# A change to a kernel

A Trainium2 kernel in raw Bass. Each change is traced through the code before it is run; then its result is given, and at the end why.

## The inputs

From the reference program:

~~~python
D_MODEL = 1024
BATCH = 1
SEQ = 256
DEPTH = 2
HEAD_DIM = 64
N_MIX_HEADS = 12
SWA_KV_HEADS = 3
SWA_WINDOW = 128
DIL_GROUPS = ((128, 1), (512, 4), (2048, 16))
DIL_HEADS = 4
MAX_DIL = 16
N_MEM = 256
MEM_HEADS = 4
BLOCK = 128
N_BUCKETS = 32
MAX_DISTANCE = 2048
D_FF = 3584
N_EXPERTS = 8
TOP_K = 2
EPS = 1e-5
NEG = -1e30
SWA_IN = N_MIX_HEADS * HEAD_DIM + 2 * SWA_KV_HEADS * HEAD_DIM + MEM_HEADS * HEAD_DIM
DIL_IN = len(DIL_GROUPS) * 3 * DIL_HEADS * HEAD_DIM + MEM_HEADS * HEAD_DIM
SWA_CAT = N_MIX_HEADS * HEAD_DIM + MEM_HEADS * HEAD_DIM
DIL_CAT = DIL_HEADS * HEAD_DIM + MEM_HEADS * HEAD_DIM
kernel_name = "hybrid_swa_sink_dilated_moe_trunk"
_drawn_inputs = setup_inputs
def setup_inputs(seed: int = 0) -> dict:
    key = jax.random.key(seed)
    ks = iter(jax.random.split(key, 32))
    f32 = jnp.float32
    n_even, n_odd = (DEPTH + 1) // 2, DEPTH // 2
    def nrm(shape, scale):
        return jax.random.normal(next(ks), shape, f32) * scale
    def gain(shape):
        return 1.0 + nrm(shape, 0.02)
    d = D_MODEL
    return {
        "x": nrm((BATCH, SEQ, d), 1.0),
        "mem": nrm((BATCH, N_MEM, d), 1.0),
        "rel_bias_table": nrm((N_BUCKETS, N_MIX_HEADS), 0.2),
        "mem_norm": gain((d,)),
        "norm_mix": gain((DEPTH, d)),
        "norm_ffn": gain((DEPTH, d)),
        "final_norm": gain((d,)),
        "swa_w_in": nrm((n_even, d, SWA_IN), d ** -0.5),
        "swa_sinks": nrm((n_even, N_MIX_HEADS), 0.5),
        "swa_w_mem_kv": nrm((n_even, d, 2 * MEM_HEADS * HEAD_DIM), d ** -0.5),
        "swa_w_out": nrm((n_even, SWA_CAT, d), SWA_CAT ** -0.5),
        "dil_w_in": nrm((n_odd, d, DIL_IN), d ** -0.5),
        "dil_w_mem_kv": nrm((n_odd, d, 2 * MEM_HEADS * HEAD_DIM), d ** -0.5),
        "dil_w_out": nrm((n_odd, DIL_CAT, d), DIL_CAT ** -0.5),
        "ffn_gate": nrm((n_even, d, D_FF), d ** -0.5),
        "ffn_up": nrm((n_even, d, D_FF), d ** -0.5),
        "ffn_down": nrm((n_even, D_FF, d), D_FF ** -0.5),
        "router": nrm((n_odd, d, N_EXPERTS), d ** -0.5),
        "moe_gate": nrm((n_odd, N_EXPERTS, d, D_FF), d ** -0.5),
        "moe_up": nrm((n_odd, N_EXPERTS, d, D_FF), d ** -0.5),
        "moe_down": nrm((n_odd, N_EXPERTS, D_FF, d), D_FF ** -0.5),
    }
def setup_inputs(seed=0):
    import zlib
    import numpy as np
    out = dict(_drawn_inputs(seed))
    spreads = {}
    factors = {'mem_norm': 6.672,
     'norm_mix': 5.164,
     'final_norm': 7.513,
     'swa_sinks': 6.37,
     'norm_ffn': 3.579}
    for name, (base, spread) in spreads.items():
        noise = np.random.default_rng([zlib.crc32(name.encode()), seed]).standard_normal(out[name].shape)
        drawn = base * np.exp(spread * noise) if base else spread * noise
        out[name] = __import__('jax').numpy.asarray(drawn.astype(out[name].dtype))
    for name, factor in factors.items():
        out[name] = (out[name] * factor).astype(out[name].dtype)
    return out
~~~

## The kernel

This version passes the check below. Parts that the changes do not touch are left out, as marked.

~~~python
from contextlib import ExitStack
import numpy as np
import concourse.bass as bass
from concourse import mybir
F32 = mybir.dt.float32
F32R = mybir.dt.float32r
I32 = mybir.dt.int32
ACT = mybir.ActivationFunctionType
ALU = mybir.AluOpType
AX = mybir.AxisListType
P = 128
D = 1024
SEQ = 256
TILES = SEQ // P
KT = D // P
DFF = 3584
FCH = 512
STEPS = DFF // FCH
FT = FCH // P
NE = 8
HD = 64
NH = 12
MH = 4
ITEMS = NH + MH
NEG = -1e30
LOWEST = -3e38
EPS = 1e-5
RAW = 6
CUT = 3
UNIT = 2048
SWA_IN = 1408
DIL_IN = 2560
MAX_OVER = (2 * SEQ) // (P + 1)
JOBS = NE + MAX_OVER
COLS = JOBS + 1
RLEN = 3 * P
CHUNKS = (
# ... lines 38 to 43 left out
FFN_UNITS = STEPS * 6
def plan_units():
    first, n, ffn = [], 0, None
    for name, _, rows, _ in CHUNKS:
        if name == "di" and ffn is None:
            ffn, n = n, n + FFN_UNITS
        first.append(n)
        n += rows // 4
    return first, ffn, n
FIRST, FFN0, MOE0 = plan_units()
C_SI, C_SO, C_DI, C_DO = 2, 5, 7, 12
ACT_EV = [sum(CHUNKS[i][0] not in ("so", "do") for i in range(c + 1)) for c in range(len(CHUNKS))]
DVE_EV = [sum(2 if CHUNKS[i][0] in ("so", "do") else 1 for i in range(c + 1)) for c in range(len(CHUNKS))]
TR_BANKS = [4, 4, 4, 4, 4, 2, 4]
TR0 = [sum(TR_BANKS[:i]) for i in range(len(TR_BANKS) + 1)]
T_MEM, T_MIX0, T_CAT0, T_FFN0, T_MIX1, T_CAT1, T_ROUTE = range(7)
XT_FREE = [0, FIRST[C_SI], FIRST[C_SO], FFN0, FIRST[C_DI], FIRST[C_DO]]
EV_MOE = TILES * STEPS
def t5_bucket(dist):
    d = np.maximum(dist, 0)
    ratio = np.maximum(d, 1).astype(np.float32) / np.float32(16)
    large = 16 + (np.log(ratio).astype(np.float32) / np.float32(np.log(2048 / 16)) * 16).astype(np.int32)
    return np.where(d < 16, d, np.minimum(large, 31))
# ... lines 67 to 86 left out
def wait(eng, sem, value):
    if not isinstance(value, int) or value > 0:
        eng.wait_ge(sem, value)
def free(ap, *dims):
    return bass.AP(ap.tensor, ap.offset, [list(ap.ap[0])] + [list(d) for d in dims])
def trunk(nc, x, mem, rel_bias_table, mem_norm, norm_mix, norm_ffn, final_norm, swa_w_in, swa_sinks,
# ... lines 93 to 103 left out
    bias_rows = [nc.dram_tensor(f"bias_rows_{i}", (NH, RLEN), F32, kind="Internal").ap() for i in range(2)]
    ctx = ExitStack()
    with ctx:
        def sb(name, shape, dt=F32, scope=ctx):
            return scope.enter_context(nc.sbuf_tensor(name, shape, dt))
        def sem(name):
            return ctx.enter_context(nc.semaphore(name))
# ... lines 111 to 119 left out
        mats = sb("mats", [P, 5 * P + 80])
        stats = sb("stats", [P, 64])
        ident, anti, before, ones, iota = (mats[:, i * P:(i + 1) * P] for i in range(5))
        tri, eps, expert_no = mats[:, 640:704], mats[:, 704:705], mats[:, 705:713]
# ... lines 124 to 147 left out
            rt = sb("rt", [P, 1024], scope=glu)
            rw = sb("rw", [P, KT, NE], scope=glu)
            pos = sb("pos", [P, TILES, COLS], scope=glu)
            comb = sb("comb", [P, TILES, COLS], scope=glu)
# ... lines 152 to 158 left out
        ps = ctx.enter_context(nc.psum_tensor("ps", [P, 8, 512], F32))
# ... lines 160 to 164 left out
        hi_ready, lo_ready, units_done = sem("hi_ready"), sem("lo_ready"), sem("units_done")
# ... lines 166 to 169 left out
        chunk_done, ev_act, ev_dve, y0_done = sem("chunk_done"), sem("ev_act"), sem("ev_dve"), sem("y0_done")
# ... lines 171 to 186 left out
        yhi_ready, ylo_ready, sc_done, h_added = sem("yhi_ready"), sem("ylo_ready"), sem("sc_done"), sem("h_added")
# ... lines 188 to 196 left out
        def kv(layer, i, t, col):
            src = proj[:, t, col:col + HD] if i < NH else memkv[:, layer, t, col:col + HD]
            return src
        B_U, B_G, B_Y = (0, 1), (2, 3), ((4, 5), (6, 7))
        B_X, B_PUT, B_SC = (6, 7), 3, (1, 3, 6, 7)
        B_LG, B_RANK = (4, 6), 5
        def uses(c, rounds):
            return c // RAW + 1 + rounds
        def token_banks(op, t):
            n = TR_BANKS[op] // TILES
            return [(t * n + i, i) for i in range(n)]
        def part(x3, half, t):
            return x3[:, 4 * half:4 * half + 4, t * P:(t + 1) * P]
        def four(bank):
            return ps[:, bank, :].rearrange("p (k t) -> p k t", k=4)
        K2 = SWA_IN
        def keys_twice(t):
            dst = free(proj[:, t, K2:K2 + 1], (2 * HD, 3), (HD, 2), (1, HD))
            col = 768 - CHUNKS[C_SI + 1][3]
            return dst, free(ps[:, 4 + 2 * ((C_SI + 1) % 2) + t, col:col + 1], (HD, 3), (0, 2), (1, HD))
        def span(c):
            for k, (_, width, rows_, _) in enumerate(CHUNKS):
                if FIRST[k] <= c < FIRST[k] + rows_ // 4:
                    return 4 * width
            return UNIT
        @block.sync
        def _(sp):
            for t in range(TILES):
                sp.dma_start(hn[:, t, :], mem[0, t * P:(t + 1) * P, :]).then_inc(mem_in[t], 16)
            def load(c, rounds, src):
                wait(sp, lo_ready, c + RAW * rounds - RAW + 1)
                dst = raw[:, c % RAW, 0:span(c)].rearrange("p (k f) -> p k f", k=src.shape[-2])
                sp.dma_start(dst, src).then_inc(raw_full[c % RAW], 16)
            def load_chunks(lo, hi):
                for k in range(lo, hi):
                    name, width, rows_, off = CHUNKS[k]
                    for i in range(rows_ // 4):
                        load(FIRST[k] + i, 0, chunk_w[name][:, 4 * i:4 * i + 4, off:off + width])
# ... lines 235 to 249 left out
            load_chunks(C_DI, len(CHUNKS))
            def load_expert(job, e):
                for i in range(4):
                    load(MOE0 + i, STEPS * job, moe_in[i // 2][:, bass.ds(e, 1), i % 2 * 4:i % 2 * 4 + 4, 0:FCH])
# ... lines 254 to 277 left out
            def load_gain(k):
                if k >= 2:
                    pool.wait_ge(hn_done, 2 * (k - 2) + 2)
                pool.dma_start(gain[:, k % 2, :], bass.AP(gains[k].tensor, gains[k].offset, [[0, P], [1, D]]))\
                    .then_inc(gain_in[k % 2], 16)
# ... lines 283 to 290 left out
            def load_bias(layer):
                b = bias_rows[layer]
                for n in range(3):
                    src = bass.AP(b.tensor, b.offset + 4 * n * RLEN, [[1, P], [RLEN, 4], [1, SEQ]])
                    pool.dma_start(bias[:, 4 * n:4 * n + 4, :], src).then_inc(bias_in, 16)
# ... lines 296 to 305 left out
        def _(act):
            act.dma_start(mats[:, :], index_mats).then_inc(const_in, 16)
            nxt = [0]
            preloads = [0]
            def cut(c, rounds):
                act.wait_ge(raw_full[c % RAW], 16 * uses(c, rounds))
                wait(act, units_done, c + RAW * rounds - CUT + 1)
                act.activation(whi[:, c % CUT, 0:span(c)], raw[:, c % RAW, 0:span(c)], ACT.Copy).then_inc(hi_ready, 1)
            def cut_upto(n):
                while nxt[0] < n:
                    cut(nxt[0], 0)
                    nxt[0] += 1
            def preload(func):
                column = 48 + preloads[0]
                preloads[0] += 1
                act.activation(stats[:, column:column + 1], eps, func)
            def norm_root(k, t, src):
                scratch = h if k == 0 else hn
                act.activation(scratch[:, t, :], src[:, t, :], ACT.Square,
                               accum_out=ssq[:, 2 * k + t:2 * k + t + 1]).then_inc(sq_done, 1)
                act.wait_ge(sq_done, 2 * k + t + 1)
                act.activation(std[:, 2 * k + t:2 * k + t + 1], ssq[:, 2 * k + t:2 * k + t + 1], ACT.Sqrt, bias=eps,
                               scale=1.0 / D).then_inc(std_done, 1)
            def xT_hi(op, t):
                if (op, t) != (T_MIX0, 0):
                    wait(act, units_done, XT_FREE[op])
                for b, half in token_banks(op, t):
                    act.wait_ge(tr_done, TR0[op] + b + 1)
                    act.activation(part(xhi, half, t), four(b), ACT.Copy).then_inc(xhi_ready, 1)
            def chunk_out(c, dst):
                cut_upto(FIRST[c] + CHUNKS[c][2] // 4 + 2)
                act.wait_ge(chunk_done, c + 1)
                if c == C_SI + 1:
                    act.activation(*keys_twice(0), ACT.Copy)
                act.activation(dst, ps[:, 4 + 2 * (c % 2), 0:CHUNKS[c][1]], ACT.Copy).then_inc(ev_act, 1)
# ... lines 341 to 364 left out
            def glu_silu(t, ev, signal, value):
                act.wait_ge(signal, value)
                act.activation(silu[:, t, :], ps[:, B_G[t], :], ACT.Silu).then_inc(silu_ready, 1)
            def glu_thi(t, ev, unit):
                act.wait_ge(t_done, ev + 1)
                wait(act, units_done, unit)
                act.activation(thi[:, :, t * P:(t + 1) * P], ps[:, B_G[t], :].rearrange("p (k t) -> p k t", k=FT),
                               ACT.Copy).then_inc(thi_ready, 1)
# ... lines 373 to 452 left out
            act.wait_ge(top_in, 1)
            act.activation(rt[:, 160:176], rt[:, 160:176], ACT.Exp).then_inc(top_exp, 1)
            preload(ACT.Silu)
            def gather_hi(q):
                for b in range(2):
                    act.wait_ge(gx_done, 2 * q + b + 1)
                    act.activation(xhi[:, 4 * b:4 * b + 4, 0:P], four(B_X[b]), ACT.Copy).then_inc(gxhi, 1)
            def gather_put(q):
                act.wait_ge(put_done, q + 1)
                act.activation(put_next[:, :], ps[:, B_PUT, 0:SEQ], ACT.Copy).then_inc(put_out, 1)
                act.activation(gate_next[:, :], ps[:, B_PUT, SEQ:SEQ + 1], ACT.Copy).then_inc(put_out, 1)
            def y_hi(prev):
                act.wait_ge(units_done, prev * FFN_UNITS + FFN_UNITS + MOE0)
                for b in range(2):
                    act.activation(yhi[:, b * 512:(b + 1) * 512], ps[:, B_Y[0][b], :], ACT.Copy, scale=gate[:, 0:1])\
                        .then_inc(yhi_ready, 1)
            def expert(prev=None, final=False):
                first = prev is None
                job = 0 if first else prev + 1
                r = job * STEPS
                if first:
                    for i in range(3, 6):
                        cut(MOE0 + i, 0)
                    gather_put(0)
                else:
                    for i in range(2):
                        cut(MOE0 + i, r)
                    y_hi(prev)
                    for i in range(2, 6):
                        cut(MOE0 + i, r)
                glu_silu(0, r + EV_MOE, units_done, r * 6 + MOE0 + 4)
                if not first:
                    act.wait_ge(sc_done, 4 * prev + 4)
                act.wait_ge(put_out, 2 * job + 2)
                act.activation(put[:, :], put_next[:, :], ACT.Copy).then_inc(put_now, 1)
                act.activation(gate[:, :], gate_next[:, :], ACT.Copy).then_inc(put_now, 1)
                glu_thi(0, r + EV_MOE, r * 6 + MOE0 + 4)
                with act.Fori(1, STEPS) as s:
                    rs = s + job * STEPS
                    for i in range(4):
                        cut(MOE0 + i, rs)
                    glu_silu(0, rs + EV_MOE, units_done, rs * 6 + MOE0 + 2)
                    for i in range(2):
                        cut(MOE0 + 4 + i, rs)
                    glu_thi(0, rs + EV_MOE, rs * 6 + MOE0 + 4)
                if not final:
                    gather_hi(job + 1)
                    gather_put(job + 1)
# ... lines 501 to 513 left out
        def _(dve):
            nxt = [0]
            chain = [0]
            def link(ins):
                chain[0] += 1
                ins.then_inc(dve_chain, 1)
                dve.wait_ge(dve_chain, chain[0])
            def cut(c, rounds):
                dve.wait_ge(hi_ready, c + RAW * rounds + 1)
                n = span(c)
                dve.tensor_tensor(wlo[:, c % CUT, 0:n], raw[:, c % RAW, 0:n], whi[:, c % CUT, 0:n].bitcast(F32),
                                  ALU.subtract).then_inc(lo_ready, 1)
            def cut_upto(n):
                while nxt[0] < n:
                    cut(nxt[0], 0)
                    nxt[0] += 1
            def norm(k, t, src):
                dve.wait_ge(std_done, 2 * k + t + 1)
                dve.reciprocal(rstd[:, 2 * k + t:2 * k + t + 1], std[:, 2 * k + t:2 * k + t + 1]).then_inc(rstd_done, 1)
                dve.wait_ge(rstd_done, 2 * k + t + 1)
                if k == 1:
                    dve.wait_ge(x_gain_in, 16)
                else:
                    dve.wait_ge(gain_in[k % 2], 16 * (k // 2 + 1 - k % 2))
                dve.scalar_tensor_tensor(hn[:, t, :], src[:, t, :], rstd[:, 2 * k + t:2 * k + t + 1],
                                         gain[:, k % 2, :], ALU.mult, ALU.mult).then_inc(hn_done, 1)
            def xT_lo(op, t):
                for b, half in token_banks(op, t):
                    dve.wait_ge(xhi_ready, TR0[op] + b + 1)
                    dve.tensor_tensor(part(xlo, half, t), four(b), part(xhi, half, t).bitcast(F32), ALU.subtract)\
                        .then_inc(xlo_ready, 1)
            def chunk_out(c, dst):
                cut_upto(FIRST[c] + CHUNKS[c][2] // 4 + 2)
                dve.wait_ge(units_done, FIRST[c] + CHUNKS[c][2] // 4)
                if c == C_SI + 1:
                    dve.tensor_copy(*keys_twice(1))
                dve.tensor_copy(dst, ps[:, 5 + 2 * (c % 2), 0:CHUNKS[c][1]]).then_inc(ev_dve, 1)
            def chunk_add(c, t):
                cols = slice(CHUNKS[c][3], CHUNKS[c][3] + 512)
                if t == 0:
                    dve.wait_ge(chunk_done, c + 1)
                else:
                    dve.wait_ge(units_done, FIRST[c] + CHUNKS[c][2] // 4)
                dve.tensor_tensor(h[:, t, cols], h[:, t, cols], ps[:, 4 + 2 * (c % 2) + t, :], ALU.add)\
                    .then_inc(ev_dve, 1)
# ... lines 559 to 561 left out
            def attention(layer, factors, weights):
                base = ITEMS * layer
                for n in range(1, ITEMS + 3):
                    i = n - 1
                    if i < ITEMS:
# ... lines 567 to 583 left out
                        dve.tensor_scalar(free(sm[:, 32 + i:33 + i], (16, 2)), free(sm[:, i:i + 1], (16, 2)), -0.125,
                                          None, ALU.mult).then_inc(nm_ready, 1)
                    i = n - 3
                    if 0 <= i < ITEMS:
# ... lines 588 to 601 left out
            def memory_out(layer, t, dst):
                dve.wait_ge(o_done, 4 * (4 * layer + 4))
                dve.tensor_tensor(dst.rearrange("p (i d) -> p i d", i=MH),
                                  ps[:, 7, t * SEQ:(t + 1) * SEQ].rearrange("p (i d) -> p i d", i=MH),
                                  free(sm[:, 108 + 16 * t:109 + 16 * t], (1, MH), (0, HD)), ALU.mult)\
                    .then_inc(cat_done, 1)
            def factors0():
                f = sm[:, 128:152].rearrange("p (q i) -> p q i", q=2)
                es = sm[:, 152:176].rearrange("p (q i) -> p q i", q=2)
                nm2 = sm[:, 176:200].rearrange("p (q i) -> p q i", q=2)
                sink2 = free(sm[:, 256:257], (0, 2), (1, NH))
                dve.wait_ge(sink_in, 16)
                link(dve.tensor_scalar(sm[:, 256:268], sm[:, 496:508], -1.0, None, ALU.mult))
                link(dve.tensor_tensor(nm2, nm[:, :, 0:NH], sink2, ALU.min))
                dve.tensor_tensor(f, nm2, nm[:, :, 0:NH], ALU.subtract)
                dve.tensor_tensor(es, nm2, sink2, ALU.subtract).then_inc(fexp_in, 1)
            def weights0():
                f = sm[:, 128:152].rearrange("p (q i) -> p q i", q=2)
                es = sm[:, 152:176].rearrange("p (q i) -> p q i", q=2)
                tmp = sm[:, 200:224].rearrange("p (q i) -> p q i", q=2)
                dve.wait_ge(fexp_out, 1)
                link(dve.tensor_tensor(tmp, f, den[:, :, 0:NH], ALU.mult))
                link(dve.tensor_tensor(tmp, tmp, es, ALU.add))
                link(dve.reciprocal(tmp, tmp))
                link(dve.tensor_tensor(wts[:, :, 0:NH], f, tmp, ALU.mult))
            def factors1():
                f = sm[:, 128:152].rearrange("p (q g i) -> p q g i", q=2, g=3)
                low = sm[:, 176:184].rearrange("p (q i) -> p q i", q=2)
                link(dve.tensor_tensor(low, nm[:, :, 0:4], nm[:, :, 4:8], ALU.min))
                link(dve.tensor_tensor(low, low, nm[:, :, 8:12], ALU.min))
                for g in range(3):
                    last = dve.tensor_tensor(f[:, :, g, :], low, nm[:, :, 4 * g:4 * g + 4], ALU.subtract)
                last.then_inc(fexp_in, 1)
            def weights1():
# ... lines 636 to 646 left out
                link(last)
            def glu_mul(t, ev):
                dve.wait_ge(silu_ready, ev + 1)
                dve.tensor_tensor(act_h[:, t, :], ps[:, B_U[t], :], silu[:, t, :], ALU.mult).then_inc(act_ready, 1)
            def glu_tlo(t, ev):
                dve.wait_ge(thi_ready, ev + 1)
                dve.tensor_tensor(tlo[:, :, t * P:(t + 1) * P], ps[:, B_G[t], :].rearrange("p (k t) -> p k t", k=FT),
                                  thi[:, :, t * P:(t + 1) * P].bitcast(F32), ALU.subtract).then_inc(tlo_ready, 1)
# ... lines 655 to 704 left out
            def ffn_add(t):
                if t == 0:
                    dve.wait_ge(y0_done, 1)
                else:
                    dve.wait_ge(units_done, FFN0 + FFN_UNITS)
                for b in range(2):
                    dve.tensor_tensor(h[:, t, b * 512:(b + 1) * 512], h[:, t, b * 512:(b + 1) * 512],
                                      ps[:, B_Y[t][b], :], ALU.add).then_inc(ffn_added, 1)
            ffn_add(0)
            norm(3, 0, h)
# ... lines 715 to 741 left out
            def n_lo(t):
                dve.wait_ge(nhi_ready, t + 1)
                dve.tensor_tensor(nlo[:, t, :], hn[:, t, :], nhi[:, t, :].bitcast(F32), ALU.subtract)\
                    .then_inc(nlo_ready, 1)
# ... lines 746 to 759 left out
            link(dve.tensor_tensor(eq.rearrange("p (t c) -> p t c", t=2), eq.rearrange("p (t c) -> p t c", t=2),
                                   free(tri[:, 0:1], (0, 2), (1, 64)), ALU.mult))
            link(dve.tensor_tensor(gt, gt, eq, ALU.add))
            dve.tensor_reduce(top, l3, AX.X, ALU.max)
            link(dve.tensor_reduce(rank, gt.rearrange("p (t f) -> p t f", f=NE), AX.X, ALU.add))
            dve.tensor_scalar(sel, rank, 2.0, None, ALU.is_lt).then_inc(rank_in, 1)
            dve.tensor_tensor(ex, l3, free(top, (1, 2), (0, NE)), ALU.subtract).then_inc(top_in, 1)
            n_lo(1)
            dve.wait_ge(rank_in, 1)
            dve.wait_ge(rank_done, 1)
            p1 = rt[:, 368:384].rearrange("p (t e) -> p t e", t=2)
            over = rt[:, 384:392]
            link(dve.scalar_tensor_tensor(rt[:, 368:384], ps[:, B_RANK, 0:16], 1.0, sel, ALU.add, ALU.mult))
            link(dve.tensor_scalar(pos[:, :, 0:NE], p1, -1.0, None, ALU.add))
            dve.wait_ge(rank_done, 2)
            dve.tensor_copy(rt[:, 576:584], ps[:, B_RANK + 2, 0:NE])
            for t in range(TILES):
                dve.tensor_scalar(pick[:, t, :], iota, pos[:, t, 0:1], None, ALU.is_equal).then_inc(pick_ready, 1)
            def combine_gates():
                dve.wait_ge(top_exp, 1)
                link(dve.tensor_tensor(ex, ex, sel.rearrange("p (t e) -> p t e", t=2), ALU.mult))
                link(dve.tensor_reduce(tot, ex, AX.X, ALU.add))
                link(dve.reciprocal(tot, tot))
                link(dve.tensor_tensor(comb[:, :, 0:NE], ex, free(tot, (1, 2), (0, NE)), ALU.mult))
                dve.tensor_scalar(over, rt[:, 576:584], float(P), None, ALU.is_gt).then_inc(comb_ready, 1)
            def table_of_jobs():
                dve.wait_ge(comb_ready, 1)
                om = rt[:, 400:464].rearrange("p (e f) -> p e f", e=NE)
                link(dve.tensor_tensor(om, free(over, (0, NE), (1, NE)), tri3, ALU.mult))
                link(dve.tensor_reduce(rt[:, 392:400], om, AX.X, ALU.add))
                oh = rt[:, 464:464 + NE * MAX_OVER]
                for o in range(MAX_OVER):
                    last = dve.scalar_tensor_tensor(oh[:, NE * o:NE * o + NE], rt[:, 392:400], float(o), over,
                                                    ALU.is_equal, ALU.mult)
                link(last)
                oh3 = oh.rearrange("p (o e) -> p o e", e=NE)
                pr = rt[:, 512:512 + NE * MAX_OVER].rearrange("p (o e) -> p o e", e=NE)
                red = rt[:, 560:560 + MAX_OVER]
                for t in range(TILES):
                    link(dve.tensor_tensor(pr, oh3, free(rt[:, 368 + 8 * t:369 + 8 * t], (0, MAX_OVER), (1, NE)),
                                           ALU.mult))
                    link(dve.tensor_reduce(red, pr, AX.X, ALU.add))
                    link(dve.tensor_scalar(pos[:, t, NE:JOBS], red, -1.0 - P, None, ALU.add))
                    link(dve.tensor_tensor(pr, oh3, free(comb[:, t, 0:1], (0, MAX_OVER), (1, NE)), ALU.mult))
                    link(dve.tensor_reduce(comb[:, t, NE:JOBS], pr, AX.X, ALU.add))
                link(dve.tensor_tensor(pr, oh3, free(expert_no, (0, MAX_OVER), (1, NE)), ALU.mult))
                dve.tensor_reduce(rt[:, 570:570 + MAX_OVER], pr, AX.X, ALU.add)
                link(dve.tensor_reduce(rt[:, 569:570], over, AX.X, ALU.add))
                link(dve.tensor_scalar(rt[:, 568:569], rt[:, 569:570], NE - 2.0, None, ALU.add))
                dve.tensor_copy(jobs_i[0:1, 0:2 + MAX_OVER], rt[0:1, 568:570 + MAX_OVER]).then_inc(table_ready, 1)
            def build_pick(q):
                wait(dve, put_done, q)
                for t in range(TILES):
                    dve.tensor_scalar(pick[:, t, :], iota, pos[:, t, bass.ds(q, 1)], None, ALU.is_equal)\
                        .then_inc(pick_ready, 1)
            def gather_lo(q):
                for b in range(2):
                    dve.wait_ge(gxhi, 2 * q + b + 1)
                    dve.tensor_tensor(xlo[:, 4 * b:4 * b + 4, 0:P], four(B_X[b]),
                                      xhi[:, 4 * b:4 * b + 4, 0:P].bitcast(F32), ALU.subtract).then_inc(gxlo, 1)
            def y_lo(prev):
                for b in range(2):
                    dve.wait_ge(yhi_ready, 2 * prev + 1 + b)
                    dve.scalar_tensor_tensor(ylo[:, b * 512:(b + 1) * 512], ps[:, B_Y[0][b], :], gate[:, 0:1],
                                             yhi[:, b * 512:(b + 1) * 512].bitcast(F32), ALU.mult, ALU.subtract)\
                        .then_inc(ylo_ready, 1)
            def add_scattered(prev):
                for n in range(4):
                    dve.wait_ge(sc_done, 4 * prev + 1 + n)
                    t, b = n // 2, n % 2
                    dve.tensor_tensor(h[:, t, b * 512:(b + 1) * 512], h[:, t, b * 512:(b + 1) * 512],
                                      ps[:, B_SC[n], :], ALU.add).then_inc(h_added, 1)
            def expert(prev=None, final=False):
                first = prev is None
                job = 0 if first else prev + 1
                r = job * STEPS
                if first:
                    table_of_jobs()
                    for i in range(3, 6):
                        cut(MOE0 + i, 0)
                    glu_mul(0, EV_MOE)
                    build_pick(1)
                else:
                    for i in range(2):
                        cut(MOE0 + i, r)
                    y_lo(prev)
                    if not final:
                        build_pick(job + 1)
                    for i in range(2, 6):
                        cut(MOE0 + i, r)
                    glu_mul(0, r + EV_MOE)
                    add_scattered(prev)
                glu_tlo(0, r + EV_MOE)
                with dve.Fori(1, STEPS) as s:
                    rs = s + job * STEPS
                    for i in range(4):
                        cut(MOE0 + i, rs)
                    glu_mul(0, rs + EV_MOE)
                    for i in range(2):
                        cut(MOE0 + 4 + i, rs)
                    glu_tlo(0, rs + EV_MOE)
                if not final:
                    gather_lo(job + 1)
            cut_upto(MOE0 + 3)
            combine_gates()
            gather_lo(0)
            expert()
            dve.wait_ge(table_ready, 1)
            middle = dve.value_load(jobs_i[0:1, 0:1], min_val=NE - 2, max_val=JOBS - 2)
            with dve.Fori(0, middle) as prev:
                expert(prev)
            expert(middle, True)
            y_lo(middle + 1)
            add_scattered(middle + 1)
            for t in range(TILES):
                norm(5, t, h)
        @block.tensor
        def _(pe):
            def three(dst, ahi, alo, bhi, blo, start, stop):
                pe.matmul(dst, ahi, bhi, start=start, stop=False)
                pe.matmul(dst, ahi, blo, start=False, stop=False)
                return pe.matmul(dst, alo, bhi, start=False, stop=stop)
            def transpose_x(op, t):
                turned = op in (T_CAT0, T_CAT1)
                for b, half in token_banks(op, t):
                    for j in range(4):
                        kt = 4 * half + j
                        dst, src = ps[:, b, j * P:(j + 1) * P], hn[:, t, kt * P:(kt + 1) * P]
                        if turned:
                            last = pe.matmul(dst, src, anti, start=True, stop=True)
                        else:
                            last = pe.transpose(dst, src, ident)
                    last.then_inc(tr_done, 1)
            def norm_transposed(k, op, t):
                pe.wait_ge(hn_done, 2 * k + t + 1)
                transpose_x(op, t)
            def chunk(c, op=None, between=None):
                _, width, rows_, _ = CHUNKS[c]
                if c >= 2:
                    pe.wait_ge(ev_act, ACT_EV[c - 2])
                    pe.wait_ge(ev_dve, DVE_EV[c - 2])
                n_units = rows_ // 4
                if op is None:
                    order = [(i, t) for i in range(n_units) for t in range(TILES)]
                else:
                    order = [(i, t) for t in range(TILES) for i in range(n_units)]
                for step, (i, t) in enumerate(order):
                    u = FIRST[c] + i
                    pe.wait_ge(lo_ready, u + 1)
                    if op is not None:
                        pe.wait_ge(xlo_ready, TR0[op] + t * n_units + i + 1)
                    dst = ps[:, 4 + 2 * (c % 2) + t, 0:width]
                    for j in range(4):
                        kt = 4 * i + j
                        cols = slice(j * width, (j + 1) * width)
                        last = three(dst, xhi[:, kt, t * P:(t + 1) * P], xlo[:, kt, t * P:(t + 1) * P],
                                     whi[:, u % CUT, cols], wlo[:, u % CUT, cols], kt == 0, kt == 4 * n_units - 1)
                    if t == TILES - 1:
                        last.then_inc(units_done, 1)
                    elif i == n_units - 1:
                        last.then_inc(chunk_done, 1)
                    if step == 0 and between is not None:
                        between()
            def attention(layer):
                base = ITEMS * layer
                for n in range(ITEMS + 4):
# ... lines 926 to 961 left out
                    if 0 <= i < ITEMS:
# ... lines 963 to 974 left out
                        last.then_inc(o_done, 1)
            def in_tile(c, rounds, t, bank, half):
                for j in range(4):
                    kt = 4 * half + j
                    cols = slice(j * FCH, (j + 1) * FCH)
                    last = three(ps[:, bank[t], :], xhi[:, kt, t * P:(t + 1) * P], xlo[:, kt, t * P:(t + 1) * P],
                                 whi[:, c % CUT, cols], wlo[:, c % CUT, cols], kt == 0, kt == KT - 1)
                return last
            def unit_in(c, rounds, tiles, bank, half, first_tile_done=None):
                pe.wait_ge(lo_ready, c + RAW * rounds + 1)
                for t in range(tiles):
                    last = in_tile(c, rounds, t, bank, half)
                    if first_tile_done is not None and t == 0:
                        last.then_inc(first_tile_done, 1)
                last.then_inc(units_done, 1)
            def out_tile(c, t, half, final):
                for j in range(2):
                    ft = 2 * half + j
                    for b in range(2):
                        cols = slice(j * D + b * 512, j * D + b * 512 + 512)
                        last = three(ps[:, B_Y[t][b], :], thi[:, ft, t * P:(t + 1) * P],
                                     tlo[:, ft, t * P:(t + 1) * P], whi[:, c % CUT, cols], wlo[:, c % CUT, cols],
                                     False, final and half == 1 and j == 1)
                return last
            def unit_out(c, rounds, tiles, half, final=False):
                pe.wait_ge(lo_ready, c + RAW * rounds + 1)
                for t in range(tiles):
                    last = out_tile(c, t, half, final)
                last.then_inc(units_done, 1)
            def hidden_t(t, ev):
                pe.wait_ge(act_ready, ev + 1)
                for j in range(FT):
                    last = pe.transpose(ps[:, B_G[t], j * P:(j + 1) * P], act_h[:, t, j * P:(j + 1) * P], ident)
                last.then_inc(t_done, 1)
            def products_in(c, rounds, tiles, ev=None):
                for i in range(2):
                    unit_in(c + i, rounds, tiles, B_U, i)
                if ev is not None:
                    pe.wait_ge(tlo_ready, ev)
                unit_in(c + 2, rounds, tiles, B_G, 0)
                unit_in(c + 3, rounds, tiles, B_G, 1, g_done if tiles > 1 else None)
            def clear_y(tiles):
                for t in range(tiles):
                    for b in range(2):
                        pe.matmul(ps[:, B_Y[t][b], :], zero[:, 0:P], zero[:, :], start=True, stop=False)
            pe.wait_ge(const_in, 16)
            for t in range(TILES):
                norm_transposed(0, T_MEM, t)
            chunk(0, T_MEM)
            def x_transposed():
                for t in range(TILES):
                    norm_transposed(1, T_MIX0, t)
            chunk(1, T_MEM, x_transposed)
            chunk(C_SI, T_MIX0)
            pe.wait_ge(onehot_in, 16)
            pe.wait_ge(table_in, 16)
            pe.wait_ge(table_one, 1)
            for g in range(4):
                n = NH if g == 0 else 4
                heads = table[:, 0:NH] if g == 0 else table[:, 4 * g - 4:4 * g]
                last = pe.matmul(ps[0:n, g, 0:RLEN], heads, onehot[:, g, :], start=True, stop=True)
            last.then_inc(rows_mm, 1)
            for c in range(C_SI + 1, C_SO):
# ... lines 1038 to 1042 left out
            def mixed_transposed(layer, op, t):
                pe.wait_ge(cat_done, 2 * layer + t + 1)
                transpose_x(op, t)
# ... lines 1046 to 1064 left out
            with pe.Fori(1, STEPS) as s:
# ... lines 1066 to 1069 left out
                unit_out(FFN0 + 3, s, TILES, 1)
            pe.wait_ge(tlo_ready, EV_MOE)
            for t in range(TILES):
                for i in range(2):
                    u = FFN0 + FFN_UNITS - 2 + i
                    pe.wait_ge(lo_ready, u + 1)
                    last = out_tile(u, t, i, True)
                    if t == 1:
                        last.then_inc(units_done, 1)
# ... lines 1079 to 1096 left out
                        cols = slice(kt * 512, (kt + 1) * 512)
                        last = three(ps[:, 4 + 2 * (c % 2) + t, :], xhi[:, kt, t * P:(t + 1) * P],
                                     xlo[:, kt, t * P:(t + 1) * P], whi[:, u % CUT, cols], wlo[:, u % CUT, cols],
                                     kt == 0, kt == 3)
                    last.then_inc(chunk_done if t == 0 else units_done, 1)
                    if t == 0 and c == C_DO:
                        mixed_transposed(1, T_CAT1, 1)
            pe.wait_ge(rw_in, 16)
            for t in range(TILES):
                norm_transposed(4, T_ROUTE, t)
                for kt in range(KT):
                    if kt % 4 == 0:
                        pe.wait_ge(xtf_ready, 2 * t + kt // 4 + 1)
                    last = pe.matmul(ps[:, B_LG[t], 0:NE], xtf[:, kt, t * P:(t + 1) * P], rw[:, kt, :],
                                     start=kt == 0, stop=kt == KT - 1)
            last.then_inc(logit_done, 1)
            pe.wait_ge(rank_in, 1)
            sel = [rt[:, 336 + NE * t:336 + NE * (t + 1)] for t in range(TILES)]
            pe.matmul(ps[:, B_RANK, 0:NE], before, sel[0], start=True, stop=True)
            pe.matmul(ps[:, B_RANK, NE:2 * NE], ones, sel[0], start=True, stop=False)
            pe.matmul(ps[:, B_RANK, NE:2 * NE], before, sel[1], start=False, stop=True).then_inc(rank_done, 1)
            pe.matmul(ps[:, B_RANK + 2, 0:NE], ones, sel[0], start=True, stop=False)
            pe.matmul(ps[:, B_RANK + 2, 0:NE], ones, sel[1], start=False, stop=True).then_inc(rank_done, 1)
            def gather(q):
                pe.wait_ge(pick_ready, 2 * q + 2)
                for kt in range(KT):
                    dst = ps[:, B_X[kt // 4], kt % 4 * P:(kt % 4 + 1) * P]
                    for n, (t, part) in enumerate([(t, part) for t in range(TILES) for part in (nhi, nlo)]):
                        last = pe.matmul(dst, part[:, t, kt * P:(kt + 1) * P], pick[:, t, :], start=n == 0, stop=n == 3)
                    if kt % 4 == 3:
                        last.then_inc(gx_done, 1)
            def gather_put(q):
                for t in range(TILES):
                    pe.transpose(ps[:, B_PUT, t * P:(t + 1) * P], pick[:, t, :].bitcast(F32), ident)
                pe.wait_ge(comb_ready, 1)
                for t in range(TILES):
                    last = pe.matmul(ps[:, B_PUT, SEQ:SEQ + 1], pick[:, t, :].bitcast(F32), comb[:, t, bass.ds(q, 1)],
                                     start=t == 0, stop=t == 1)
                last.then_inc(put_done, 1)
            def scatter(prev, final=False):
                pe.wait_ge(put_now, 2 * prev + 2)
                pe.wait_ge(ylo_ready, 2 * prev + 2)
                if not final:
                    pe.wait_ge(put_out, 2 * prev + 4)
                for n in range(4):
                    t, b = n // 2, n % 2
                    pe.matmul(ps[:, B_SC[n], :], put[:, t * P:(t + 1) * P], yhi[:, b * 512:(b + 1) * 512],
                              start=True, stop=False)
                    pe.matmul(ps[:, B_SC[n], :], put[:, t * P:(t + 1) * P], ylo[:, b * 512:(b + 1) * 512],
                              start=False, stop=True).then_inc(sc_done, 1)
            def expert(prev=None, final=False):
                first = prev is None
                job = 0 if first else prev + 1
                r = job * STEPS
                if first:
                    for i in range(2):
                        pe.wait_ge(gxlo, i + 1)
                        unit_in(MOE0 + i, 0, 1, B_U, i)
                    for i in range(2):
                        unit_in(MOE0 + 2 + i, 0, 1, B_G, i)
                    gather_put(0)
                else:
                    pe.wait_ge(gxlo, 2 * job + 2)
                    products_in(MOE0, r, 1)
                    scatter(prev)
                clear_y(1)
                hidden_t(0, r + EV_MOE)
                with pe.Fori(1, STEPS) as s:
                    rs = s + job * STEPS
                    products_in(MOE0 - 2, rs, 1, rs + EV_MOE)
                    unit_out(MOE0 + 2, rs, 1, 0)
                    hidden_t(0, rs + EV_MOE)
                    unit_out(MOE0 + 3, rs, 1, 1)
                if not first:
                    pe.wait_ge(h_added, 4 * prev + 4)
                if not final:
                    gather(job + 1)
                    gather_put(job + 1)
                pe.wait_ge(tlo_ready, r + EV_MOE + STEPS)
                for i in range(2):
                    unit_out(MOE0 + FFN_UNITS - 2 + i, r, 1, i, True)
            pe.wait_ge(nlo_ready, 2)
            pe.wait_ge(zero_set, 2)
            gather(0)
            expert()
            pe.wait_ge(table_ready, 1)
            middle = pe.value_load(jobs_i[0:1, 0:1], min_val=NE - 2, max_val=JOBS - 2)
            with pe.Fori(0, middle) as prev:
                expert(prev)
            expert(middle, True)
            scatter(middle + 1, True)
_INS = ["x", "mem", "rel_bias_table", "mem_norm", "norm_mix", "norm_ffn", "final_norm", "swa_w_in", "swa_sinks",
        "swa_w_mem_kv", "swa_w_out", "dil_w_in", "dil_w_mem_kv", "dil_w_out", "ffn_gate", "ffn_up", "ffn_down",
        "router", "moe_gate", "moe_up", "moe_down"]
def kernel(**inputs):
    import concourse.bacc as bacc
    from concourse.bass_utils import run_bass_kernel_spmd
    nc = bacc.Bacc("TRN2", target_bir_lowering=False, num_devices=1)
    index_mats, bias_onehot = shape_constants()
    arrays = {name: np.ascontiguousarray(inputs[name]) for name in _INS}
    arrays["index_mats"], arrays["bias_onehot"] = index_mats, bias_onehot
    args = [nc.dram_tensor(f"in_{name}", a.shape, mybir.dt.from_np(a.dtype), kind="ExternalInput").ap()
            for name, a in arrays.items()]
    out = nc.dram_tensor("out_trunk", (1, SEQ, D), F32, kind="ExternalOutput").ap()
# ... lines 1201 to 1204 left out
~~~

## The check

Each version is built for the chip and then run in the instruction-level simulator with its race detector on. The run must end, and the outputs must be finite and agree with the reference within bounds. A version can fail by a data race, a semaphore race, a deadlock, NaN or inf, wrong values, a read of memory that it has not written, or a refusal by the build. The simulator fills memory that was never written with NaN and refuses most reads of bytes that still belong to an earlier tile. The race detector takes semaphore waits and drains, with what follows from them, as order. Queue order serves between TensorE's matmuls and transposes, except in the row-tile case below; on another engine it does not order a compute instruction's write after an earlier compute instruction's read, whatever the distance. It also counts as data races, when nothing orders them, two engines on one PSUM bank and 32-partition quadrant, reads included; two matmuls from different row tiles of one tiling mode into one bank and quadrant; and two Pool instructions in which different Q7 cores both read or both write the same 16 partitions, the cores being counted from each operand's start partition. A wait on an engine's compute instruction covers its earlier compute instructions. Most reads of SBUF or PSUM bytes last written under another tensor's name are refused, padding included.

## Change 1, to the kernel above

~~~diff
--- before.py
+++ after.py
@@ -793,18 +793,19 @@
                                                     ALU.is_equal, ALU.mult)
                 link(last)
                 oh3 = oh.rearrange("p (o e) -> p o e", e=NE)
-                pr = rt[:, 512:512 + NE * MAX_OVER].rearrange("p (o e) -> p o e", e=NE)
-                red = rt[:, 560:560 + MAX_OVER]
-                for t in range(TILES):
-                    link(dve.tensor_tensor(pr, oh3, free(rt[:, 368 + 8 * t:369 + 8 * t], (0, MAX_OVER), (1, NE)),
-                                           ALU.mult))
-                    link(dve.tensor_reduce(red, pr, AX.X, ALU.add))
-                    link(dve.tensor_scalar(pos[:, t, NE:JOBS], red, -1.0 - P, None, ALU.add))
-                    link(dve.tensor_tensor(pr, oh3, free(comb[:, t, 0:1], (0, MAX_OVER), (1, NE)), ALU.mult))
-                    link(dve.tensor_reduce(comb[:, t, NE:JOBS], pr, AX.X, ALU.add))
-                link(dve.tensor_tensor(pr, oh3, free(expert_no, (0, MAX_OVER), (1, NE)), ALU.mult))
-                dve.tensor_reduce(rt[:, 570:570 + MAX_OVER], pr, AX.X, ALU.add)
+                both = free(oh[:, 0:1], (0, 2), (NE, MAX_OVER), (1, NE))
+                n = NE * MAX_OVER
+                place, gates = (free(rt[:, c:c + 1], (n, 2), (NE, MAX_OVER), (1, NE)) for c in (600, 600 + 2 * n))
+                number = rt[:, 600 + 4 * n:600 + 5 * n].rearrange("p (o e) -> p o e", e=NE)
+                dve.tensor_tensor(place, both, free(rt[:, 368:369], (NE, 2), (0, MAX_OVER), (1, NE)), ALU.mult)
+                dve.tensor_tensor(gates, both, free(comb[:, 0, 0:1], (COLS, 2), (0, MAX_OVER), (1, NE)), ALU.mult)
+                link(dve.tensor_tensor(number, oh3, free(expert_no, (0, MAX_OVER), (1, NE)), ALU.mult))
+                red = rt[:, 560:560 + 2 * MAX_OVER].rearrange("p (t o) -> p t o", t=2)
+                dve.tensor_reduce(red, place, AX.X, ALU.add)
+                dve.tensor_reduce(comb[:, :, NE:JOBS], gates, AX.X, ALU.add)
+                dve.tensor_reduce(rt[:, 570:570 + MAX_OVER], number, AX.X, ALU.add)
                 link(dve.tensor_reduce(rt[:, 569:570], over, AX.X, ALU.add))
+                dve.tensor_scalar(pos[:, :, NE:JOBS], red, -1.0 - P, None, ALU.add)
                 link(dve.tensor_scalar(rt[:, 568:569], rt[:, 569:570], NE - 2.0, None, ALU.add))
                 dve.tensor_copy(jobs_i[0:1, 0:2 + MAX_OVER], rt[0:1, 568:570 + MAX_OVER]).then_inc(table_ready, 1)
             def build_pick(q):
@@ -829,16 +830,26 @@
                     t, b = n // 2, n % 2
                     dve.tensor_tensor(h[:, t, b * 512:(b + 1) * 512], h[:, t, b * 512:(b + 1) * 512],
                                       ps[:, B_SC[n], :], ALU.add).then_inc(h_added, 1)
+            def step(rs, last=False):
+                for i in range(4):
+                    cut(MOE0 + i, rs)
+                glu_mul(0, rs + EV_MOE)
+                cut(MOE0 + 4, rs)
+                if last:
+                    glu_tlo(0, rs + EV_MOE)
+                cut(MOE0 + 5, rs)
+                if not last:
+                    glu_tlo(0, rs + EV_MOE)
             def expert(prev=None, final=False):
                 first = prev is None
                 job = 0 if first else prev + 1
                 r = job * STEPS
                 if first:
-                    table_of_jobs()
                     for i in range(3, 6):
                         cut(MOE0 + i, 0)
                     glu_mul(0, EV_MOE)
                     build_pick(1)
+                    table_of_jobs()
                 else:
                     for i in range(2):
                         cut(MOE0 + i, r)
@@ -850,19 +861,16 @@
                     glu_mul(0, r + EV_MOE)
                     add_scattered(prev)
                 glu_tlo(0, r + EV_MOE)
-                with dve.Fori(1, STEPS) as s:
-                    rs = s + job * STEPS
-                    for i in range(4):
-                        cut(MOE0 + i, rs)
-                    glu_mul(0, rs + EV_MOE)
-                    for i in range(2):
-                        cut(MOE0 + 4 + i, rs)
-                    glu_tlo(0, rs + EV_MOE)
+                with dve.Fori(1, STEPS - 1 if final else STEPS) as s:
+                    step(s + job * STEPS)
+                if final:
+                    step(job * STEPS + STEPS - 1, True)
                 if not final:
                     gather_lo(job + 1)
+            cut_upto(MOE0 + 2)
+            gather_lo(0)
             cut_upto(MOE0 + 3)
             combine_gates()
-            gather_lo(0)
             expert()
             dve.wait_ge(table_ready, 1)
             middle = dve.value_load(jobs_i[0:1, 0:1], min_val=NE - 2, max_val=JOBS - 2)
@@ -879,6 +887,9 @@
                 pe.matmul(dst, ahi, bhi, start=start, stop=False)
                 pe.matmul(dst, ahi, blo, start=False, stop=False)
                 return pe.matmul(dst, alo, bhi, start=False, stop=stop)
+            def keep_warm(bank, n):
+                for _ in range(n):
+                    pe.matmul(ps[:, bank, 0:SEQ], ident, mats[:, 0:SEQ], start=True, stop=True)
             def transpose_x(op, t):
                 turned = op in (T_CAT0, T_CAT1)
                 for b, half in token_banks(op, t):
@@ -1020,6 +1031,7 @@
             pe.wait_ge(const_in, 16)
             for t in range(TILES):
                 norm_transposed(0, T_MEM, t)
+            keep_warm(7, 4)
             chunk(0, T_MEM)
             def x_transposed():
                 for t in range(TILES):
@@ -1103,13 +1115,17 @@
                         mixed_transposed(1, T_CAT1, 1)
             pe.wait_ge(rw_in, 16)
             for t in range(TILES):
+                if t > 0:
+                    keep_warm(B_LG[1], 5)
                 norm_transposed(4, T_ROUTE, t)
+                keep_warm(B_LG[1], 1)
                 for kt in range(KT):
                     if kt % 4 == 0:
                         pe.wait_ge(xtf_ready, 2 * t + kt // 4 + 1)
                     last = pe.matmul(ps[:, B_LG[t], 0:NE], xtf[:, kt, t * P:(t + 1) * P], rw[:, kt, :],
                                      start=kt == 0, stop=kt == KT - 1)
             last.then_inc(logit_done, 1)
+            keep_warm(7, 5)
             pe.wait_ge(rank_in, 1)
             sel = [rt[:, 336 + NE * t:336 + NE * (t + 1)] for t in range(TILES)]
             pe.matmul(ps[:, B_RANK, 0:NE], before, sel[0], start=True, stop=True)
@@ -1135,13 +1151,16 @@
                 last.then_inc(put_done, 1)
             def scatter(prev, final=False):
                 pe.wait_ge(put_now, 2 * prev + 2)
-                pe.wait_ge(ylo_ready, 2 * prev + 2)
                 if not final:
                     pe.wait_ge(put_out, 2 * prev + 4)
+                pe.wait_ge(yhi_ready, 2 * prev + 2)
                 for n in range(4):
                     t, b = n // 2, n % 2
                     pe.matmul(ps[:, B_SC[n], :], put[:, t * P:(t + 1) * P], yhi[:, b * 512:(b + 1) * 512],
                               start=True, stop=False)
+                pe.wait_ge(ylo_ready, 2 * prev + 2)
+                for n in range(4):
+                    t, b = n // 2, n % 2
                     pe.matmul(ps[:, B_SC[n], :], put[:, t * P:(t + 1) * P], ylo[:, b * 512:(b + 1) * 512],
                               start=False, stop=True).then_inc(sc_done, 1)
             def expert(prev=None, final=False):
@@ -1149,6 +1168,9 @@
                 job = 0 if first else prev + 1
                 r = job * STEPS
                 if first:
+                    keep_warm(1, 2)
+                    gather(0)
+                    keep_warm(1, 1)
                     for i in range(2):
                         pe.wait_ge(gxlo, i + 1)
                         unit_in(MOE0 + i, 0, 1, B_U, i)
@@ -1177,7 +1199,6 @@
                     unit_out(MOE0 + FFN_UNITS - 2 + i, r, 1, i, True)
             pe.wait_ge(nlo_ready, 2)
             pe.wait_ge(zero_set, 2)
-            gather(0)
             expert()
             pe.wait_ge(table_ready, 1)
             middle = pe.value_load(jobs_i[0:1, 0:1], min_val=NE - 2, max_val=JOBS - 2)
~~~

### Trace

1. The diff, in order.
 - `table_of_jobs`: the per-tile loop becomes batched operations over `rt[:, 600:720]`, `red` at 560:566, `comb` and `pos`, with fewer `link`s.
 - DVE `step(rs, last)`: in the final job `glu_tlo` goes between cuts 4 and 5 of the last step.
 - First `expert` on DVE: `table_of_jobs()` moves behind `build_pick(1)`.
 - DVE tail: `gather_lo(0)` moves ahead of `cut_upto(MOE0 + 3)` and `combine_gates()`.
 - `keep_warm(bank, n)`: dummy matmuls into bank 7 (start), 6 and 7 (router), and 1 (first expert).
 - `scatter`: the four `yhi` products come first, behind a new `yhi_ready` wait; `ylo_ready` is awaited after them.
 - `gather(0)` moves into the first PE `expert`.

2. Shapes in `table_of_jobs`. MAX_OVER = 512 // 129 = 3, JOBS = 11, COLS = 12, n = 24. `place` is 600:648, `gates` 648:696 and `number` 696:720, inside the 1024 columns. `red` is 560:566 and ends below 568. `both` is (0,2),(8,3),(1,8) over `oh`. The second operands are (8,2),(0,3),(1,8) from 368 and (12,2),(0,3),(1,8) from `comb`. These pick tile t, expert e, the same values as the old loop. All have three free dims, and the Trainium skill's page on DVE scalar operands gives tensor_tensor three 3-D patterns, partitions being counted apart. The reductions end in [P,2,3], [P,2,3] and [P,3], which match `red`, `comb[:, :, 8:11]` and 570:573.

3. Are the dropped links needed? The Trainium skill's VectorE page says a DVE read after a DVE write needs a semaphore. `oh` ends with `link(last)`. `place` and `gates` carry no link, but `link(... number ...)` follows, and a wait on an instruction covers earlier ones, so the three reductions read finished data. `link(dve.tensor_reduce(rt[:, 569:570], ...))` covers `red`, the `comb` columns and 570:573 before `pos` reads `red`. The link on 568 covers `pos` and precedes the `jobs_i` copy, so 568:573 are complete there. `p1` and `comb[:, :, 0:NE]` were linked earlier. Reads and writes on `comb` touch disjoint columns (0:8 against 8:11).

4. Who else might use rt 600:720? Lines 746 to 759 are left out, so the places of `eq` and `gt` are not seen. Their printed users are on DVE, long before, with links after the last reads (`link` on `rank`, then on `p1` and `pos`), so even an overlap would be ordered there.

5. Moving `table_of_jobs` after `build_pick(1)`. `build_pick(1)` needs `pos` column 1, written by the link on `pos[:, :, 0:NE]`, and `put_done` 1. PE gives that in `gather_put(0)`, after `comb_ready`, which `combine_gates()` raises before `expert()`. PE reaches `gather_put(0)` through units MOE0 to MOE0+3, whose cuts are 0..2 earlier and 3 before `glu_mul`. No cycle appears among these.
 Columns 8:10 of `pos` are read only for q >= 8, after the table's links on the same engine. PE reads of `comb` at q >= 8 follow `pick_ready` counts raised after the table. For q = 1, PE waits `pick_ready` 4, now before the table, but column 1 is already written, and PE gets there only after `tlo_ready` counts that follow the table. SP's use of `table_ready` is in left-out lines; DVE's path to the table now needs loads MOE0+3..5 first. Those belong to job 0, but SP's order cannot be seen.

6. `gather_lo(0)` before `combine_gates`. It waits `gxhi` 1 and 2 from ACT, which follow `gx_done`. PE `gather(0)` waits `pick_ready` 2, `nlo_ready` 2 and `zero_set` 2, the first two raised by DVE above this point. ACT's Exp needs `top_in`, raised earlier too. DVE's `cut_upto(MOE0 + 2)` and cut MOE0+2 need ACT cuts with `units_done` at most MOE0, already reached. Nothing in the gather waits on `comb_ready`, so it closes.

7. `step` in the final job. Six trips before were s = 1..6; now `Fori(1, 6)` gives 1..5 and the explicit call takes STEPS - 1 = 6. In that trip ACT does cuts 0..3, silu, cuts 4 and 5, then `glu_thi`. Its cut 5 needs `units_done` MOE0+6rs+3, that is through `unit_out(MOE0 + 2)`; `glu_thi` needs `t_done` and MOE0+6rs+4. PE's `unit_out(MOE0 + 3)` needs lo of cut 3 only. So DVE's `glu_tlo` does not depend on its own cut 5. PE then waits `tlo_ready`, runs unit 40 (cut 4) and unit 41 (cut 5): the order of `lo_ready` counts is unchanged.

8. `keep_warm` operands: `ident` and `mats[:, 0:256]`, both F32 and loaded under `const_in`, which PE awaits first. 256 fp32 columns fit half a bank. At the start, bank 7 is next written by chunk 1 tile 1, whose kt == 0 matmul has start set; TensorE writes land in issue order. T_MEM transposes sit in banks 0..3 and chunk 0 in 4 and 5, so no reader meets bank 7.

9. Router. Bank 6 was last read by `chunk_add(13, 0)` (4 + 2*1 + 0 = 6). The first `keep_warm(6, 1)` follows `pe.wait_ge(hn_done, 9)`. `norm(4, 0)` needs the complete h tile 0, hence that add, and it is on the same engine: covered. A simultaneous `chunk_add(13, 1)` reads bank 7, a different bank. The five matmuls at t = 1 touch bank 6 too, before its logits, which begin with start. `keep_warm(7, 5)` comes after `hn_done` 10, so `chunk_add(13, 1)` is done; DVE then reads logits in 4 and 6, not 7. The rank group in bank 7 starts afresh afterwards, and DVE reads it at `rank_done` 2.

10. Bank 1 in the first expert: its T_ROUTE transpose from tile 0 was copied out before `xtf_ready` 2, which PE awaited. Tiles = 1 keeps `B_U` on bank 0. `gather(0)` still follows `nlo_ready` and `zero_set`, and banks 6 and 7 were read before the second `pick_ready`.

11. `scatter`. Does the delayed `ylo_ready` release something early? For prev = 0 the `yhi` products need `put_now` 2, `put_out` 4 and `yhi_ready` 2; ACT's `y_hi(0)` brings exactly 2, a middle prev brings 2*prev+2. Banks 1, 3, 6 and 7 are free: 6 and 7 by `gxlo`, 3 by `put_out`, and earlier sums by `h_added`. DVE's `y_lo` reads banks 4 and 5 meanwhile, a disjoint set. `clear_y` on 4 and 5 still follows `ylo_ready`. Each group has its own bank, so its start clears no other partial sum. In the final call, `put_now` covers ACT's last read of bank 3, and `h_added` 4*middle+4 was awaited by the last expert. `sc_done` still counts four, in order, after both products, so `put`, `gate` and `ylo` are not overwritten early.

12. Weighing: no printed line gives a fault. The riskiest new access is `keep_warm(B_LG[1], 1)` at t = 0, on a bank DVE has just read; `pe.wait_ge(hn_done, 2 * k + t + 1)` closes it. The remaining doubt is a deadlock through SP's unseen wait on `table_ready`. A pass is the forecast.

Verdict before the run: it passes the check (chance of passing: 84 in 100).

### Result

The version passed the check.

## Why change 1 passed

A near version failed with a data race:

~~~text
PsumBankConflict: PSUM bank conflict (core 0): PE WRITE(ps) and the earlier DVE READ(ps) both use PSUM bank 7, partitions 0-31, and nothing orders them: the earlier instruction is DVE instruction #378 and engine PE is only synchronized with DVE instructions through #376.
Prior Instruction I-1949 : DVE TensorTensor wait:S[units_done]>=68 out=[dt.float32@h_set+1536:[[2048, 128], [1, 512]]] in=[dt.float32@h_set+1536:[[2048, 128], [1, 512]], dt.float32@ps_set+3584:[[4096, 128], [1, 512]]] op=AluOpType.add  update:S[ev_dve]++1
[cut]
~~~

From that version to this one:

~~~diff
--- before.py
+++ after.py
@@ -1117,7 +1117,7 @@
             for t in range(TILES):
                 if t > 0:
-                    keep_warm(7, 5)
+                    keep_warm(B_LG[1], 5)
                 norm_transposed(4, T_ROUTE, t)
-                keep_warm(7, 1)
+                keep_warm(B_LG[1], 1)
                 for kt in range(KT):
                     if kt % 4 == 0:
~~~

The place most easily broken is the dummy matmuls between the router's waits. They write a whole 128-partition output, so any DVE read of the same bank must be ordered first. The skill's PSUM page and the check both count TensorE writing a bank and quadrant while VectorE reads it.

At t = 0, `norm_transposed(4, T_ROUTE, 0)` waits for `hn_done` 9. That covers DVE's norm of tile 0 and what DVE issued before it, not a later `chunk_add(13, 1)`. That add reads bank 4 + 2*1 + 1 = 7. In the near version `keep_warm(7, 1)` wrote bank 7 there. The message shows it: DVE #378 adds from `ps_set+3584`, which is 7 * 512, into h offset 1536, which is tile 1, columns from 512. PE was ordered only through #376, likely the norm behind `hn_done` 9. The PE instruction is cut off; it is likely this t = 0 call.

Here the bank is `B_LG[1]`, which is 6. Its last earlier DVE read is `chunk_add(13, 0)`, before that norm, though the calls themselves are in left-out lines. Bank 6 is next started afresh by tile 1's logits. The later `keep_warm(7, 5)` comes after `hn_done` 10, by which time the tile 1 add is done.

The trace in hindsight. The forecast was right. Step 9 decided it: `hn_done` 9 covers the bank 6 read, while "A simultaneous `chunk_add(13, 1)` reads bank 7, a different bank" is exactly the near version's collision. Step 12 then ranked `keep_warm(B_LG[1], 1)` at t = 0 as riskiest.

Step 5 is false in a range: "Columns 8:10 of `pos`" should be 8:11, since `NE:JOBS` is 8 to 11; its conclusion stands.

Steps 4, 5, 6, 9 and 10 rested partly on left-out lines: the places of `eq` and `gt`, SP's wait on the table, ACT's order around the first gather, the order of the adds and norms, and the `xtf_ready` copies. The pass settles, for the simulator, the SP deadlock doubt kept in step 12. A chip was not run.

To carry over. When filler matmuls are added, take the waits PE has passed, find the last DVE and the last ACT instruction they cover, and check that every DVE or ACT access to the chosen bank up to the next reuse lies at or before them.
